# A change to a kernel

A Trainium2 kernel in raw Bass. Each change is traced through the code before it is run; then its result is given, and at the end why.

## The inputs

From the reference program:

~~~python
D_MODEL = 1024
BATCH = 1
SEQ = 512
DEPTH = 1
HEAD_DIM = 64
N_META = 16
BLOCK_Q = 128
PAD = BLOCK_Q - N_META
SEG_BLOCKS = 8
SUB = 64
RWKV_HEADS = 6
SB_HEADS = 5
FOX_HEADS = 5
RWKV_W = RWKV_HEADS * HEAD_DIM
SB_W = SB_HEADS * HEAD_DIM
FOX_W = FOX_HEADS * HEAD_DIM
DECAY_RANK = 64
ICLR_RANK = 64
N_BRANCH = 3
SHIFT_W = 3 * RWKV_W + DECAY_RANK + ICLR_RANK
REST_W = 3 * SB_W + 3 * FOX_W + FOX_HEADS + N_BRANCH * D_MODEL
D_IN = SHIFT_W + REST_W
N_GROUPS = 4
EXPERTS_PER_GROUP = 4
N_EXPERTS = N_GROUPS * EXPERTS_PER_GROUP
TOP_K = 2
D_EXPERT = 256
NORM_EPS = 1e-6
RWKV_LN_EPS = 64e-5
NEG_INF = -1e30
kernel_name = "hybrid_rwkv7_stickbreak_fox_hiermoe"
~~~

The reference program's inputs, by name, type and shape:

~~~text
x: float32 [1, 512, 1024]
meta_tokens: float32 [16, 1024]
norm1_g: float32 [1, 1024]
w_in: float32 [1, 1024, 6277]
rwkv_mu: float32 [1, 1280]
rwkv_w_up: float32 [1, 64, 384]
rwkv_w0: float32 [1, 384]
rwkv_a_up: float32 [1, 64, 384]
rwkv_a0: float32 [1, 384]
rwkv_k_k: float32 [1, 6, 64]
rwkv_k_a: float32 [1, 6, 64]
rwkv_r_k: float32 [1, 6, 64]
rwkv_ln_g: float32 [1, 384]
rwkv_ln_b: float32 [1, 384]
fox_f_b: float32 [1, 5]
fox_q_g: float32 [1, 64]
fox_k_g: float32 [1, 64]
w_p_rwkv: float32 [1, 384, 1024]
w_p_sb: float32 [1, 320, 1024]
w_p_fox: float32 [1, 320, 1024]
w_out: float32 [1, 1024, 1024]
norm2_g: float32 [1, 1024]
moe_wg: float32 [1, 1024, 4]
moe_bg: float32 [1, 4]
moe_we: float32 [1, 1024, 16]
moe_be: float32 [1, 16]
moe_w_gate: float32 [1, 16, 1024, 256]
moe_w_up: float32 [1, 16, 1024, 256]
moe_w_down: float32 [1, 16, 256, 1024]
~~~

## The kernel

This version passes the check below. Parts that the changes do not touch are left out, as marked.

~~~python
from contextlib import ExitStack
import concourse.bass as bass
from concourse import mybir
F32 = mybir.dt.float32
U32 = mybir.dt.uint32
I32 = mybir.dt.int32
ALU = mybir.AluOpType
ACT = mybir.ActivationFunctionType
AX = mybir.AxisListType.X
P = 128
D = 1024
DC = D // P
META = 16
SEQ = 512
L = META + SEQ
HALF = L // 2
NT = SEQ // P
HD = 64
RH, SH, FH = 6, 5, 5
RW, SW, FW = RH * HD, SH * HD, FH * HD
RC = RW // P
SHIFT_W = 3 * RW + 2 * HD
SC = SHIFT_W // P
# ... lines 24 to 35 left out
CH = 64
# ... lines 37 to 44 left out
LN_EPS = 64e-5
DECAY = 0.6065306597126334
NEG = -1e30
EARLY_GATES = 5
# ... lines 49 to 69 left out
    for e, last in LOADS:
# ... lines 71 to 74 left out
PLAN = weight_slots()
SLOT_OF = {e: s for e, s, _ in PLAN}
# ... lines 77 to 92 stand in the diff
                 wp_r, wp_s, wp_f, w_out, g2, wg, bg, we, be, m_gate, m_up, m_down, out):
    n2_dram = nc.dram_tensor("n2_rows", [SEQ, D], F32, kind="Internal").ap()
    f_dram = nc.dram_tensor("forget_rows", [FH, L], F32, kind="Internal").ap()
    with ExitStack() as ctx:
        def sb(name, shape, dt=F32):
            return ctx.enter_context(nc.sbuf_tensor(name, shape, dt))
        sems = {}
        def sem(name):
            if name not in sems:
                sems[name] = ctx.enter_context(nc.semaphore(name))
            return sems[name]
        ctx.enter_context(nc.allow_non_contiguous_dma("small parameter vectors"))
        ps = ctx.enter_context(nc.psum_tensor("ps", [P, 8, 512], F32))
        psf = ps[:].rearrange("p b n -> p (b n)")
        ident = sb("ident", [P, P])
# ... lines 108 to 116 stand in the diff
        lev_st = sb("lev_st", [P, 6, CH], U32)
        reset = sb("reset", [P, L])
# ... lines 119 to 134 left out
        stat = sb("stat", [P, 16])
        f_min = sb("f_min", [P, 4])
        f_sum = sb("f_sum", [P, 4])
        f_inv = sb("f_inv", [P, 2])
        h = sb("h", [P, NT, D])
        yT_all = sb("yT_all", [P, 9, SEQ])
        yT = [yT_all[:, 3 * i:3 * i + 3, :] for i in range(3)]
# ... lines 142 to 144 left out
        def carve(shape, dt=F32, start=None):
            if start is not None:
                at[0] = start
            n = 1
            for s in shape:
                n *= s
            v = arena[:, at[0]:at[0] + n]
            at[0] += n
            assert at[0] <= ARENA, at[0]
            if len(shape) == 2:
                v = v.rearrange("p (a b) -> p a b", a=shape[0])
            if len(shape) == 3:
                v = v.rearrange("p (a b c) -> p a b c", a=shape[0], b=shape[1])
            return v
        U = carve([SC, L + 1])
        QK = carve([10, L])
        QKV_flat = arena[:, SC * (L + 1):]
        V = carve([5, 2 * SW])
        flog = carve([5, FH])
        nT = carve([DC, L])
        base = at[0]
        At = carve([RC, L], start=base)
        Rt, Bt, Kt = carve([RC, L]), carve([RC, L]), carve([RC, L])
# ... lines 168 to 192 left out
        norm_rs = [tmp_shift[:, 1, :], arena[:, ta_at + DC * RING_W:ta_at + DC * RING_W + L]]
        assert DC * RING_W + L <= 2 * RC * L
# ... lines 195 to 213 stand in the diff
        gates_hi = carve([3 * DC - GATES_H - GATES_LO, SEQ])
        gates_lo = carve([GATES_LO, SEQ], start=0)
# ... lines 216 to 279 left out
        for i, (_, cols) in enumerate(pieces):
# ... lines 281 to 308 left out
        out_bank = lambda t, k: (2 if t == 0 else 4) + k
        def qchunk(kind, i, part):
# ... lines 311 to 320 stand in the diff
            def done(ins, s=chain):
                count[s] = count.get(s, 0) + 1
                ins.then_inc(sem(s), 1)
                eng.wait_ge(sem(s), count[s])
            return done
        @block.sync
        def _(sp):
# ... lines 328 to 338 left out
            par = sem("params_in")
            for dst, src in ((muc, mu.rearrange("(c p) -> p c", p=P)),
# ... lines 341 to 345 left out
                sp.dma_start(dst, src).then_inc(par, 16)
            for i in range(1, RING):
                load_piece(i)
            par = sem("g1_in")
            sp.wait_ge(par, 16)
            swapped = lambda z, i: z.rearrange("(c h p) -> h p c", h=2, p=HD)[1 - i]
            for dst, src in ((lgc[0:64], swapped(ln_g, 0)), (lgc[64:128], swapped(ln_g, 1)), (lbc[0:64], swapped(ln_b, 0)), (lbc[64:128], swapped(ln_b, 1)),
# ... lines 353 to 360 left out
                sp.dma_start(dst, src).then_inc(par, 16)
# ... lines 362 to 378 left out
            sp.wait_ge(sem("fill_psum"), 1 + last_group(N_SHIFT + 2))
            for n in range(EARLY_GATES):
# ... lines 381 to 387 stand in the diff
            for dc in range(DC):
                if dc == 1:
# ... lines 390 to 394 left out
                for i in range(2):
                    sp.dma_start(wpr[dc % 2][64 * i:64 * i + 64, 0:3, :], wp_r[:, cs].rearrange("(c h p) n -> h p c n", h=2, p=HD)[1 - i]).then_inc(s, 16)
                for b, w in ((1, wp_s), (2, wp_f)):
                    sp.dma_start(wpr[dc % 2][:, 3 * b:3 * b + 2, :], w[0:256, cs].rearrange("(c p) n -> p c n", p=P)).then_inc(s, 16)
                    lo = 64 * (b - 1)
                    sp.dma_start(wpr[dc % 2][lo:lo + 64, 3 * b + 2, :], w[256:320, cs]).then_inc(s, 16)
                if dc == 4:
                    sp.wait_ge(sem("proj_used"), GATES_H)
                    for t in range(NT):
# ... lines 404 to 411 stand in the diff
                sp.dma_start(w1[s][:, 0, :, :], m_gate[e, :, :].rearrange("(p c) n -> p c n", c=DC)).then_inc(sem(f"moe_w{s}"), 16)
                sp.dma_start(w1[s][:, 1, :, :], m_up[e, :, :].rearrange("(p c) n -> p c n", c=DC)).then_inc(sem(f"moe_w{s}"), 16)
            def expert_out(i):
                e, s, _ = PLAN[i]
# ... lines 416 to 464 left out
        def _(pool):
            done = follow(pool, "pool_chain")
            g = nc.gpsimd
            def masked(ap, fill_in, op, pattern, base_, mult, fill=0.0):
                done(g.memset(ap, fill_in))
                done(g.affine_select(out=ap, in_=ap, pattern=pattern, compare_op=op, fill=fill, base=base_,
                                     channel_multiplier=mult))
            done(g.memset(ident[:], 1.0))
# ... lines 473 to 487 stand in the diff
            done(g.memset(reset[:, 0:1], 0.0))
            done(g.memset(reset[:, META:L:CH], 0.0), "consts_ready")
# ... lines 490 to 505 left out
            done(g.iota(iota_f[:], [[1, P]], base=0, channel_multiplier=0, allow_small_or_imprecise_dtypes=True))
            done(g.iota(iota_row[:], [[1, NE]], base=0, channel_multiplier=0, allow_small_or_imprecise_dtypes=True))
# ... lines 508 to 519 stand in the diff
                q = slice(0, P) if m < 4 else slice(64, P)
                z = QK[q, 4 + m, :]
# ... lines 522 to 528 left out
            pool.wait_ge(sem("fcum_ready"), 1)
            g.dma_start(f_dram[:, :], fcum[0:FH, :]).then_inc(sem("f_rows"), 16)
            pool.wait_ge(sem("f_rows"), 16)
# ... lines 532 to 550 stand in the diff
            def sums_in(src, ids, s):
                g.indirect_dma_start(out=so_far[:, s, :], out_offset=None, in_=src[:, :],
                                     in_offset=bass.IndirectOffsetOnAxis(ap=ids, axis=0)).then_inc(sem(f"sum_in{s}"), 16)
            def final_rows(col, s):
                g.indirect_dma_start(out=out[:, :], out_offset=bass.IndirectOffsetOnAxis(ap=dest[:, col:col + 1], axis=0),
                                     in_=yo[s], in_offset=None, bounds_check=SEQ - 1, oob_is_err=False).then_inc(sem(f"y_out{s}"), 16)
            def rows_back(col, s):
                g.indirect_dma_start(out=out[:, :], out_offset=bass.IndirectOffsetOnAxis(ap=dest[:, col:col + 1], axis=0),
                                     in_=yo[s], in_offset=None, bounds_check=SEQ - 1, oob_is_err=False, compute_op=ALU.add).then_inc(sem(f"y_out{s}"), 16)
# ... lines 560 to 603 left out
        def _(act):
# ... lines 605 to 634 left out
            def group_out():
                f = out_n[0]
                out_n[0] += 1
                _, kind, j, i = groups[f]
# ... lines 639 to 670 left out
            for n, j in enumerate(chunk_at):
# ... lines 672 to 687 left out
                if n == 7:
                    act.wait_ge(sem("cum_ready"), RC)
# ... lines 690 to 753 left out
            for c in range(RC):
                act.wait_ge(sem("var_ready"), c + 1)
# ... lines 756 to 758 left out
            done(a.activation(fl[:, 0:20], fl[:, 0:20], ACT.Exp, scale=-1.0))
            done(a.activation(fl[0:16, 20:25], fl[0:16, 20:25], ACT.Exp, scale=-1.0))
# ... lines 761 to 805 stand in the diff
                done(a.activation(gate(n), gate(n), ACT.Sigmoid), "gate_ready")
            done(a.activation(stat[:, 8:9], stat[:, 0:1], ACT.Copy), "act_phase")
# ... lines 808 to 831 left out
            def hidden_T(t, s, slot_free):
# ... lines 833 to 835 left out
                a.activation(hT[:, s, :, :].rearrange("p c n -> p (c n)"), ps[:, 3, 0:2 * P], ACT.Copy).then_inc(sem("hT_ready"), 1)
# ... lines 837 to 841 left out
            def y_low(t, s, col, stores):
# ... lines 843 to 845 left out
                a.activation(yo[s][:, 0:512], ps[:, 4, :], ACT.Copy, scale=coef[:, col:col + 1]).then_inc(sem("y_low"), 1)
# ... lines 847 to 862 left out
        def _(dve):
            v = nc.vector
            done = follow(dve, "dve_chain")
            ts, tt, stt = v.tensor_scalar, v.tensor_tensor, v.scalar_tensor_tensor
# ... lines 867 to 893 left out
            r_, k_, v_ = U[:, 0:3, 1:], U[:, 3:6, 1:], U[:, 6:9, 1:]
# ... lines 895 to 906 left out
                done(v.tensor_tensor_scan(tc_[:, c, :], reset[:], ta[:, c, :], 0.0, ALU.mult, ALU.add), "cum_ready")
# ... lines 908 to 915 left out
            dve.wait_ge(sem("consts_ready"), 1)
# ... lines 917 to 950 left out
            def gate_logits(n):
                dve.wait_ge(sem("gate_psum"), n + 1)
                done(v.tensor_copy(gate(n), ps[:, gate_bank(n), :]), "gate_out")
            dve.wait_ge(sem("g1_in"), PARAMS_B)
            done(tt(rw[:], rw[:], g2c.rearrange("p (c a) -> p c a", a=1).broadcast_to([P, DC, NG + NE]), ALU.mult))
            dve.wait_ge(sem("consts_ready"), 2)
# ... lines 957 to 1010 left out
            done(tt(flog[0:16, 4, :], flog[0:16, 4, :], fb[0:16, :], ALU.add), "f_pre")
            dve.wait_ge(sem("act_phase"), 2)
# ... lines 1013 to 1025 stand in the diff
                    done(tt(y_, y_, var, ALU.mult))
                    done(ts(y_, y_, lgc[:, c - 1:c], lbc[:, c - 1:c], ALU.mult, ALU.add))
                    done(tt(y_, y_, tc_[:, c - 1, META:], ALU.add))
                    if c < RC:
# ... lines 1030 to 1118 stand in the diff
                    dve.wait_ge(sem("gate_ready"), n + 1)
                    dve.wait_ge(sem("proj_psum"), n + 1)
# ... lines 1121 to 1125 left out
            def residual(t, k):
# ... lines 1127 to 1129 left out
                cols = slice(512 * k, 512 * k + 512)
# ... lines 1131 to 1217 left out
            def y_final(t, s, ss, col):
                for k, landed_, s_ in ((0, "down_low", "y_low"), (1, "down_psum", "y_high")):
                    dve.wait_ge(sem(landed_), t + 1)
                    cols = slice(512 * k, 512 * k + 512)
# ... lines 1222 to 1288 left out
        def _(pe):
            mm = nc.tensor.matmul
            tr = nc.tensor.transpose
# ... lines 1292 to 1351 left out
            for i in range(N_SHIFT):
                if i >= 1:
                    pe.wait_ge(slot_sem(i), landed[i])
                for j in range(2):
# ... lines 1356 to 1361 left out
                    if n == 5:
                        pe.wait_ge(sem("consts_ready"), 1)
# ... lines 1364 to 1368 left out
            def qkv_products():
                for f, (i, kind, j, k) in enumerate(groups):
# ... lines 1371 to 1377 left out
                    for c in range(DC):
                        if kind == "tail":
                            k0, r = KT[k]
# ... lines 1381 to 1386 left out
                        else:
                            nw = pieces[i][1][0][1]
                            k0, r = KT[k]
# ... lines 1390 to 1397 left out
            def gate_products():
                for n in range(3 * DC):
                    pe.wait_ge(sem(f"tile_in{n % 4}"), 16 * (n // 4 + 2))
                    if n >= 2:
                        pe.wait_ge(sem("gate_out"), n - 1)
# ... lines 1403 to 1408 left out
            def fill(count):
                for _ in range(count):
                    next(gate_steps, None)
# ... lines 1412 to 1416 left out
            pe.wait_ge(sem("act_phase"), 1)
            pe.wait_ge(sem("dve_phase"), 1)
            pe.wait_ge(sem("head_out"), 2 * RC)
            pe.wait_ge(sem("fill_out"), 2)
            pe.wait_ge(sem("consts_ready"), 2)
            quads = [slice(0, 64), slice(64, 128)]
            half = lambda q, n=CH: slice(CH * q, CH * q + n)
            def meta_units(bank, w, lhs, rhs, m, k=CH, start=True, stop=True):
                for p in range(RC):
                    for q in range(2):
                        ins = mm(ps[half(q, m), bank, p * w:(p + 1) * w], lhs(half(q, k), p), rhs(half(q, k), p), start=start, stop=stop, skip_group_check=not (start and stop))
                return ins
            mfill = dict(META_FILL)
            mrow = lambda z, n: (lambda q, p: z[q, p, 0:n])
            mid = lambda q, p: ident2[q, :]
# ... lines 1432 to 1438 stand in the diff
            msq = lambda z: mrow(z, META)
            for lv in range(1, 4):
# ... lines 1441 to 1444 left out
                meta_units(4, META, msq(mNT), msq(mT), META, META).then_inc(sem("H_psum"), 1)
# ... lines 1446 to 1449 left out
                meta_units(0, META, msq(mH), msq(mTT), META, META).then_inc(sem("G_psum"), 1)
# ... lines 1451 to 1453 left out
            meta_units(5, CH, msq(mTT), mrow(mAKV, CH), META, META).then_inc(sem("w2_psum"), 1)
# ... lines 1455 to 1472 left out
            idq = lambda r, c: ident2[r, :]
# ... lines 1474 to 1480 left out
            for p in range(RC):
                cm = lambda z: (lambda r, c: z[r, p, META + c * CH:META + (c + 1) * CH])
                um = lambda z: (lambda r, c: z[r, c, :])
                vsrc = lambda r, c: U[r, 6 + p, 1 + META + c * CH:1 + META + (c + 1) * CH]
# ... lines 1485 to 1488 left out
                side_by_side((7, cm(At), cm(Bt), 0, 0), (0, cm(Bt), cm(At), 0, 1)).then_inc(sem("n_psum"), 1)
                if p >= 1:
                    pe.wait_ge(sem("affine_ready"), 3 * p)
# ... lines 1492 to 1498 stand in the diff
                    pe.wait_ge(sem("T_ready"), 4 + 6 * p + lv)
                    side_by_side((5, um(NTm), um(Tm), 0, 1), (7, *extra[lv - 1], 0, 0)).then_inc(sem("H_psum"), 1)
# ... lines 1501 to 1517 left out
                side_by_side((5, um(TTm), um(AtT), 1, 0), (7, cm(Bt), idq, 0, 0)).then_inc(sem("w1_psum"), 1)
# ... lines 1519 to 1533 left out
            for c in range(NCH):
                for p in range(RC):
# ... lines 1536 to 1542 left out
                    for q in range(2):
                        ins = mm(ps[half(1 - q), 5 + p, c * CH:(c + 1) * CH], state[half(q), :], body(Rt, p)[half(q), c, :], start=True, stop=True)
# ... lines 1545 to 1621 stand in the diff
                        pe.wait_ge(sem("tail_scores"), gi + 1)
                    ins = mm(psf[:, o + k0:o + k1], QK[q64, cq, qs], QK[q64, ck, k0:k1], start=True, stop=True)
# ... lines 1624 to 1652 stand in the diff
            for dc in range(DC):
                pe.wait_ge(sem(f"late{dc % 2}"), LATE_IN + 16 * 6 * (dc // 2 + 1))
                bank = lambda b: (0, 1, 2, 3, 4, 5)[(n + b) % 6]
                for b in range(3):
# ... lines 1657 to 1663 stand in the diff
                        ins.then_inc(sem("proj_psum"), 1)
                for k in range(2):
                    for b in (1, 2):
                        rs = slice(64 * (b - 1), 64 * b)
                        cols = slice(256 * k, 256 * k + 256)
# ... lines 1669 to 1837 left out
~~~

## The check

Each version is built for the chip and then run in the instruction-level simulator with its race detector on. The run must end, and the outputs must be finite and agree with the reference within bounds. A version can fail by a data race, a semaphore race, a deadlock, NaN or inf, wrong values, a read of memory that it has not written, or a refusal by the build. The simulator fills memory that was never written with NaN and refuses most reads of bytes that still belong to an earlier tile.

## Change 1, to the kernel above

~~~diff
--- before.py
+++ after.py
@@ -77,16 +77,15 @@
 TURN_OF = {e: 1 + sum(z == s for _, z, _ in PLAN[:i]) for i, (e, s, _) in enumerate(PLAN)}
 SLOT0_LOADS = sum(s == 0 for _, s, _ in PLAN)
 KT = [(128 * i, min(128, L - 128 * i)) for i in range(5)]
-SB_GROUPS = [(0, 1), (2, 3), (4,)]
-SB_N = [min(SEQ, L - k0) for k0, _ in KT]
-SB_COL = (0, 0, 0, SB_N[2], SB_N[2] + SB_N[3])
-SB_W = (SB_N[0], SB_N[1], SB_N[2] + SB_N[3] + SB_N[4])
-SB_FILL = ((12, 6, 6, 8), (12, 6, 6, 8), (6, 3, 3, 4))
-FOX_GROUPS = [(0, 1), (2, 3), (4,)]
+SB, FOX = "sb", "fox"
+GROUPS = [((SB, 0), (SB, 1)), ((SB, 2), (SB, 3)), ((SB, 4), (FOX, 4)), ((FOX, 0), (FOX, 1)), ((FOX, 2), (FOX, 3))]
+SB_UNITS, FOX_FIRST = 3 * NT, 2 * NT
 FOX_N = [META + P * (i + 1) for i in range(NT)]
 FOX_AT = [sum(FOX_N[:i]) for i in range(NT + 1)]
-FOX_FILL = ((2, 3, 2), (2, 3, 2), (1, 2, 1))
-FOX_UNITS = [(g, i) for g in range(len(FOX_GROUPS)) for i in range(NT)]
+UNIT_FILL = ((2, 3, 1), (2, 4, 2), (3, 4, 2), (2, 4, 1))
+UNITS = [(g, i) for g in range(len(GROUPS)) for i in range(NT)]
+NU = len(UNITS)
+heads_of = lambda u, kind: [(j, hh) for j, (k_, hh) in enumerate(GROUPS[UNITS[u][0]]) if k_ == kind]
 GATES_H = 8
 GATES_LO = 10
 def hybrid_layer(nc, x, meta, g1, w_in, mu, w_up, w0, a_up, a0, k_k, k_a, r_k, ln_g, ln_b, f_b, q_g, k_g,
@@ -108,9 +107,8 @@
         ones = sb("ones", [P, P])
         head_ones = sb("head_ones", [P, P])
         tri_lt = sb("tri_lt", [P, P])
-        tri_sb = sb("tri_sb", [P, P])
-        neg_ones = sb("neg_ones", [P, P])
         ident2 = sb("ident2", [P, CH])
+        centre2 = sb("centre2", [P, CH])
         strict_st = sb("strict_st", [P, CH])
         incl_st = sb("incl_st", [P, CH])
         lev_ts = sb("lev_ts", [P, 6, CH], U32)
@@ -195,19 +193,9 @@
         mask_tmp = yT[0][:, 0, 0:6 * CH].rearrange("p (a b) -> p a b", a=6)
         fbias = carve([FH, FOX_AT[NT]], start=base)
         fcum = carve([L])
-        s_a = carve([2, 2 * SEQ])
-        carve([64])
-        key_tile = carve([4 * sum(SB_W)])
-        starts = [2 * sum(SB_W[:b]) for b in range(4)]
-        s_b = [key_tile[:, starts[b]:starts[b + 1]].rearrange("p (j n) -> p j n", j=2) for b in range(3)]
-        s_c = [key_tile[:, starts[3] + starts[b]:starts[3] + starts[b + 1]].rearrange("p (j n) -> p j n", j=2) for b in range(3)]
-        of_tile = lambda z, i: z[min(i, 2)][0:KT[i][1], :, SB_COL[i]:SB_COL[i] + SB_N[i]]
-        p_f = key_tile[:, 0:4 * L].rearrange("p (a j n) -> p a j n", a=2, j=2)
-        pT = key_tile[:, 4 * L:4 * L + 4 * 5 * P].rearrange("p (a j k n) -> p a j k n", a=2, j=2, k=5)
-        assert 4 * L + 4 * 5 * P <= 4 * sum(SB_W)
-        later_flat = yT[2].rearrange("p a n -> p (a n)")
-        later_0 = later_flat[:, 0:2 * SB_N[1]].rearrange("p (j n) -> p j n", j=2)
-        later_1 = later_flat[:, 2 * SB_N[1]:2 * SB_N[1] + 2 * SB_N[2]].rearrange("p (j n) -> p j n", j=2)
+        s_e = carve([2, 2 * L]).rearrange("p a (j n) -> p a j n", j=2)
+        p_f = carve([2, 2 * L]).rearrange("p a (j n) -> p a j n", j=2)
+        pT = carve([4, 5 * P]).rearrange("p (a j) (k n) -> p a j k n", a=2, k=5)
         gate_w = carve([4, DC, P])
         early_w = yT_all[:, 3:9, :].rearrange("p a n -> p (a n)").rearrange("p (s c n) -> p s c n", s=EARLY_SLOTS, c=DC)
         weights_of_gate = lambda n: early_w[:, n % EARLY_SLOTS, :, :] if n < EARLY_GATES else gate_w[:, (n + 1) % 4, :, :]
@@ -311,10 +299,13 @@
             if i < 4:
                 return {"sb": 0, "fox": 4}[kind] + 2 * part + i // 2, 64 * (i % 2)
             return 8 + part, {"sb": 0, "fox": 64}[kind]
-        def sticks(b, nh):
-            return ps[:, 2 * b:2 * b + nh, 0:SB_W[b]]
-        def stick(i, j):
-            return ps[0:KT[i][1], 2 * min(i, 2) + j, SB_COL[i]:SB_COL[i] + SB_N[i]]
+        def scores_of(u, j0, nh):
+            n = FOX_N[UNITS[u][1]]
+            stride = 512 if n <= 512 else n
+            o = 1536 * (u % 2) + stride * j0
+            return psf[:, o:o + nh * stride].rearrange("p (j n) -> p j n", j=nh)[:, :, 0:n]
+        def weights_of(u, j0, nh):
+            return p_f[:, u % 2, j0:j0 + nh, 0:FOX_N[UNITS[u][1]]]
         block = ctx.enter_context(nc.Block())
         def follow(eng, chain):
             count = {}
@@ -381,7 +372,7 @@
                 gate_weights(n)
             sp.wait_ge(sem("dve_phase"), 2)
             sp.wait_ge(sem("act_phase"), 2)
-            sp.wait_ge(sem("ln_psum"), 2 * RC)
+            sp.wait_ge(sem("ln_psum"), RC)
             for n in range(EARLY_GATES, 3 * DC):
                 gate_weights(n)
             sp.wait_ge(sem("dve_phase"), 3)
@@ -404,8 +395,8 @@
                         sp.dma_start(h[:, t, :], x[t * P:(t + 1) * P, :]).then_inc(sem(f"tile_in{t}"), 16)
                 if dc == 1:
                     sp.wait_ge(sem("dve_phase"), 4)
-                    sp.wait_ge(sem("act_phase"), 4)
-                    sp.wait_ge(sem("of_psum"), len(FOX_UNITS))
+                    sp.wait_ge(sem("act_phase"), 3)
+                    sp.wait_ge(sem("of_psum"), NU)
                     sp.dma_start(wout[:], w_out.rearrange("(c p) n -> p c n", p=P)).then_inc(sem("wout_in"), 16)
             def expert_in(i):
                 e, s, _ = PLAN[i]
@@ -473,15 +464,14 @@
             done(g.affine_select(out=ident[:], in_=ident[:], pattern=[[1, P]], compare_op=ALU.is_equal, fill=0.0, base=0,
                                  channel_multiplier=-1), "ident_ready")
             done(g.memset(ones[:], 1.0))
-            done(g.memset(neg_ones[:], -1.0))
             masked(tri_lt[:], 1.0, ALU.is_gt, [[1, P]], 0, -1)
-            masked(tri_sb[:], -1.0, ALU.is_ge, [[-1, P]], 0, 1)
             done(g.memset(head_ones[:], 0.0))
             for i in range(2):
                 done(g.memset(head_ones[64 * i:64 * i + 64, 64 * i:64 * i + 64], 1.0))
             for i in range(2):
                 q = slice(64 * i, 64 * i + 64)
                 masked(ident2[q, :], 1.0, ALU.is_equal, [[1, CH]], 0, -1)
+                done(g.tensor_scalar(centre2[q, :], ident2[q, :], 1.0 / HD, None, ALU.subtract))
                 masked(strict_st[q, :], 1.0, ALU.is_gt, [[1, CH]], 0, -1)
                 masked(incl_st[q, :], 1.0, ALU.is_ge, [[1, CH]], 0, -1)
             done(g.memset(reset[:], 1.0))
@@ -508,12 +498,10 @@
             done(g.iota(fall_row[:], [[-1, NE]], base=NE, channel_multiplier=0, allow_small_or_imprecise_dtypes=True))
             done(g.iota(dump_id[:], [[0, 1]], base=SEQ + 1, channel_multiplier=1, allow_small_or_imprecise_dtypes=True))
             done(g.iota(choice_id[:], [[SEQ, 2], [P, NT]], base=1, channel_multiplier=1, allow_small_or_imprecise_dtypes=True), "consts_ready")
-            def before_query(i, nh):
-                r = KT[i][1]
-                q0 = META if i == 0 else 0
-                a = of_tile(s_c, i)[:, 0:nh, 0:r - q0]
-                g.affine_select(out=a, in_=a, pattern=[[0, nh], [1, r - q0]], compare_op=ALU.is_gt, fill=0.0, base=q0,
-                                channel_multiplier=-1).then_inc(sem("A_ready"), 1)
+            pool.wait_ge(sem("cum_ready"), RC)
+            done(g.memset(reset[:], 1.0))
+            done(g.affine_select(out=reset[:, L - P - META:L], in_=reset[:, L - P - META:L], pattern=[[-1, P + META]], compare_op=ALU.is_gt, fill=0.0,
+                                 base=META - 1, channel_multiplier=1), "consts_ready")
             pool.wait_ge(sem("rs_ready"), RC + 1)
             done(g.tensor_tensor(qg8, qg8, kgc, ALU.mult))
             for m in range(6):
@@ -532,19 +520,20 @@
             for i in range(NT):
                 src = f_dram[:, 0:FOX_N[i]].rearrange("(a h) n -> a h n", a=1).broadcast_to([P, FH, FOX_N[i]])
                 g.dma_start(fbias[:, :, FOX_AT[i]:FOX_AT[i + 1]], src).then_inc(sem("f_rows"), 16)
-            pool.wait_ge(sem("f_rows"), 16 * (NT + 1))
-            for i in range(NT):
+            def causal_bias(i):
                 d = fbias[:, :, FOX_AT[i + 1] - P:FOX_AT[i + 1]]
                 g.affine_select(out=d, in_=d, pattern=[[0, FH], [-1, P]], compare_op=ALU.is_ge, fill=NEG, base=0,
                                 channel_multiplier=1).then_inc(sem("consts_ready"), 1)
-            for gi, grp in enumerate(SB_GROUPS):
-                pool.wait_ge(sem("A_exp"), 3 * gi + 1)
-                for i in (2, 3, 4):
-                    before_query(i, len(grp))
-                pool.wait_ge(sem("A_exp"), 3 * gi + 2)
-                before_query(1, len(grp))
-                pool.wait_ge(sem("A_exp"), 3 * gi + 3)
-                before_query(0, len(grp))
+            for u in range(SB_UNITS):
+                pool.wait_ge(sem("A_exp"), u + 1)
+                nh = len(heads_of(u, SB))
+                a = p_f[:, u % 2, 0:nh, FOX_N[UNITS[u][1]] - P - META:FOX_N[UNITS[u][1]]]
+                g.affine_select(out=a, in_=a, pattern=[[0, nh], [-1, P + META]], compare_op=ALU.is_gt, fill=0.0, base=META,
+                                channel_multiplier=1).then_inc(sem("A_ready"), 1)
+                if u == NT - 1:
+                    pool.wait_ge(sem("f_rows"), 16 * (NT + 1))
+                if u >= NT - 1 and u < 2 * NT - 1:
+                    causal_bias(u - NT + 1)
             def rows_in(col, s):
                 g.indirect_dma_start(out=xg[s], out_offset=None, in_=n2_dram[:, :],
                                      in_offset=bass.IndirectOffsetOnAxis(ap=idx[:, col:col + 1], axis=0)).then_inc(sem(f"xg_in{s}"), 16)
@@ -761,45 +750,51 @@
             done(a.activation(fl[:, 0:20], fl[:, 0:20], ACT.Ln, bias=1.0))
             done(a.activation(fl[0:16, 20:25], fl[0:16, 20:25], ACT.Ln, bias=1.0), "f_ready")
             act.wait_ge(sem("dve_phase"), 2)
-            act.wait_ge(sem("ln_psum"), 2 * RC)
+            act.wait_ge(sem("ln_psum"), RC)
             act.wait_ge(sem("fnorm_done"), 6)
-            u = 0
-            for gi, grp in enumerate(SB_GROUPS):
-                nh = len(grp)
-                for b in (2, 1, 0):
-                    act.wait_ge(sem("z_psum"), u + 2 if gi >= 1 and b == 2 else u + 1)
-                    if u >= 2:
-                        act.wait_ge(sem("sp_ready"), u - 1)
-                    e = s_a[:, u % 2, 0:nh * SB_W[b]].rearrange("p (j n) -> p j n", j=nh)
-                    done(a.activation(e, sticks(b, nh), ACT.Abs))
-                    done(a.activation(e, e, ACT.Exp, scale=-1.0))
-                    done(a.activation(e, e, ACT.Ln, bias=1.0), "l_ready")
-                    u += 1
-                if gi >= 1:
-                    act.wait_ge(sem("o_psum"), gi)
-                for k, b in enumerate((2, 1, 0)):
-                    act.wait_ge(sem("w_psum"), 3 * gi + k + 1)
-                    done(a.activation(s_c[b][:, 0:nh, :], sticks(b, nh), ACT.Exp), "A_exp")
-            done(a.activation(stat[:, 8:9], stat[:, 0:1], ACT.Copy), "act_phase")
-            act.wait_ge(sem("dve_phase"), 3)
-            def probabilities(u):
-                gi, i = FOX_UNITS[u]
-                act.wait_ge(sem("m_ready"), u + 1)
-                for j in range(len(FOX_GROUPS[gi])):
+            def softplus_part(u):
+                hs = heads_of(u, SB)
+                if not hs:
+                    return
+                act.wait_ge(sem("s_ready"), u + 1)
+                if u >= 2:
+                    act.wait_ge(sem("sp_ready"), u - 1)
+                e = s_e[:, u % 2, 0:len(hs), 0:FOX_N[UNITS[u][1]]]
+                done(a.activation(e, scores_of(u, 0, len(hs)), ACT.Abs))
+                done(a.activation(e, e, ACT.Exp, scale=-1.0))
+                done(a.activation(e, e, ACT.Ln, bias=1.0), "l_ready")
+            def weights(u):
+                fx = heads_of(u, FOX)
+                if fx:
+                    act.wait_ge(sem("m_ready"), u - FOX_FIRST + 1)
+                for j, _ in fx:
                     c = 2 * (u % 2) + j
-                    z = p_f[:, u % 2, j, 0:FOX_N[i]]
+                    z = p_f[:, u % 2, j, 0:FOX_N[UNITS[u][1]]]
                     ins = a.activation(z, z, ACT.Exp, scale=-1.0, bias=f_min[:, c:c + 1], accum_out=f_sum[:, c:c + 1])
-                    done(ins, "p_ready" if j == len(FOX_GROUPS[gi]) - 1 else "act_chain")
-            probabilities(0)
-            for u, (gi, i) in enumerate(FOX_UNITS):
-                if len(FOX_GROUPS[gi]) == 2:
-                    act.wait_ge(sem("pT_psum"), u + 1)
-                    if u >= 2:
-                        act.wait_ge(sem("of_psum"), u - 1)
-                    a.activation(pT[:, u % 2, 1, 0:i + 1, :], ps[:, 3 * (u % 2) + 1, 0:(i + 1) * P].rearrange("p (k n) -> p k n", n=P), ACT.Copy).then_inc(sem("pTs_ready"), 1)
-                if u + 1 < len(FOX_UNITS):
-                    probabilities(u + 1)
-            act.wait_ge(sem("pT_psum"), len(FOX_UNITS))
+                    done(ins, "p_ready" if j == fx[-1][0] else "act_chain")
+                if u < SB_UNITS:
+                    act.wait_ge(sem("r_ready"), u + 1)
+                    z = weights_of(u, 0, len(heads_of(u, SB)))
+                    done(a.activation(z, z, ACT.Exp), "A_exp")
+            softplus_part(0)
+            weights(0)
+            softplus_part(1)
+            for u, (gi, i) in enumerate(UNITS):
+                b0, cols = 3 * (u % 2), slice(i * P, (i + 1) * P)
+                act.wait_ge(sem("pT_psum"), u + 1)
+                if u >= 2:
+                    act.wait_ge(sem("of_psum"), u - 1)
+                a.activation(pT[:, u % 2, 1, 0:i + 1, :], ps[:, b0 + 1, 0:(i + 1) * P].rearrange("p (k n) -> p k n", n=P), ACT.Copy).then_inc(sem("pTs_ready"), 1)
+                act.wait_ge(sem("of_psum"), u + 1)
+                if gi == 2:
+                    done(a.activation(yT[1][0:64, 2, cols], ps[0:64, b0 + 2, 256:256 + P], ACT.Copy))
+                    done(a.activation(yT[2][64:128, 2, cols], ps[64:128, b0 + 2, 256:256 + P], ACT.Copy), "of_used")
+                else:
+                    done(a.activation(yT[1][:, gi, cols] if gi < 2 else yT[2][:, gi - 3, cols], ps[:, b0 + 2, 256:256 + P], ACT.Copy), "of_used")
+                if u + 1 < NU:
+                    weights(u + 1)
+                if u + 2 < NU:
+                    softplus_part(u + 2)
             done(a.activation(stat[:, 8:9], stat[:, 0:1], ACT.Copy), "act_phase")
             for n in range(3 * DC):
                 act.wait_ge(sem("gate_out"), n + 1)
@@ -1013,13 +1008,8 @@
             gate_logits(1)
             for c in range(RC + 1):
                 if c < RC:
-                    dve.wait_ge(sem("ln_psum"), 2 * c + 2)
-                    mean, var, sq, y_ = (z[:, c, 0:SEQ] for z in (Bt, Kt, At, yT[0]))
-                    done(ts(mean, ps[:, 0, :], 1.0 / HD, None, ALU.mult))
-                    done(tt(sq, mean, mean, ALU.mult))
-                    done(stt(var, ps[:, 1, :], 1.0 / HD, sq, ALU.mult, ALU.subtract), "ln_used")
-                    done(ts(var, var, 0.0, LN_EPS, ALU.max, ALU.add), "var_ready")
-                    done(tt(y_, y_, mean, ALU.subtract))
+                    dve.wait_ge(sem("ln_psum"), c + 1)
+                    done(ts(Kt[:, c, 0:SEQ], ps[:, 6 + c % 2, :], 1.0 / HD, LN_EPS, ALU.mult, ALU.add), "var_ready")
                 if c >= 1:
                     var, y_ = Kt[:, c - 1, 0:SEQ], yT[0][:, c - 1, :]
                     dve.wait_ge(sem("rs_ready"), RC + 6 + c)
@@ -1030,89 +1020,73 @@
                         gate_logits(c + 1)
             done(v.memset(stat[:, 13:14], 0.0), "dve_phase")
             dve.wait_ge(sem("fcum_psum"), 1)
-            done(v.tensor_tensor_scan(fcum[0:FH, :], ones[0:FH, 0:1].broadcast_to([FH, L]), psf[0:FH, 0:L], 0.0, ALU.mult, ALU.add), "fcum_ready")
+            done(v.tensor_tensor_scan(fcum[0:FH, :], ones[0:FH, 0:1].broadcast_to([FH, L]), psf[0:FH, 2048:2048 + L], 0.0, ALU.mult, ALU.add), "fcum_ready")
             for n in range(RC + 1, EARLY_GATES):
                 gate_logits(n)
-            dve.wait_ge(sem("ln_psum"), 2 * RC)
+            dve.wait_ge(sem("ln_psum"), RC)
             dve.wait_ge(sem("fnorm_done"), 6)
-            u = 0
             gates_out, steps = EARLY_GATES, 0
-            for gi, grp in enumerate(SB_GROUPS):
-                nh = len(grp)
-                if gi >= 1:
-                    dve.wait_ge(sem("w_psum"), 3 * gi)
-                for b in (2, 1, 0):
-                    dve.wait_ge(sem("l_ready"), u + 1)
-                    done(stt(s_b[b][:, 0:nh, :], sticks(b, nh), 0.0, s_a[:, u % 2, 0:nh * SB_W[b]].rearrange("p (j n) -> p j n", j=nh), ALU.max, ALU.add))
-                    for i in ((2, 3, 4) if b == 2 else (b,)):
-                        r = KT[i][1]
-                        q0 = META if i == 0 else 0
-                        z = of_tile(s_b, i)[:, 0:nh, 0:r - q0]
-                        done(tt(z, z, tri_lt[0:r, q0:r].rearrange("p (a n) -> p a n", a=1).broadcast_to([r, nh, r - q0]), ALU.mult),
-                             *(["sp_ready"] if i in (0, 1, 4) else []))
-                    if b == 2:
-                        s2_, s3_, s4_ = (of_tile(s_b, i)[:, 0:nh, :] for i in (2, 3, 4))
-                        d = SB_N[2] - SB_N[3]
-                        done(v.tensor_copy(later_1[:, 0:nh, 0:d], s2_[:, :, 0:d]))
-                        done(tt(later_1[:, 0:nh, d:], s2_[:, :, d:], s3_, ALU.add))
-                        z = later_1[0:KT[4][1], 0:nh, SB_N[2] - SB_N[4]:]
-                        done(tt(z, z, s4_, ALU.add))
-                    if b == 1:
-                        s1_ = of_tile(s_b, 1)[:, 0:nh, :]
-                        d = SB_N[1] - SB_N[2]
-                        done(v.tensor_copy(later_0[:, 0:nh, 0:d], s1_[:, :, 0:d]))
-                        done(tt(later_0[:, 0:nh, d:], s1_[:, :, d:], later_1[:, 0:nh, :], ALU.add))
-                    u += 1
-                steps += sum(SB_FILL[gi])
-                while gates_out < EARLY_GATES + steps // DC:
+            def gates_until(steps):
+                nonlocal gates_out
+                while gates_out < min(3 * DC, EARLY_GATES + steps // DC):
                     gate_logits(gates_out)
                     gates_out += 1
-                dve.wait_ge(sem("o_psum"), gi + 1)
-                rows = 64 * nh
-                done(v.tensor_copy(yT[1][0:rows, gi, :], ps[0:rows, 4, :]), "sb_used")
-            done(v.memset(stat[:, 13:14], 0.0), "dve_phase")
-            dve.wait_ge(sem("act_phase"), 3)
-            steps = DC * (gates_out - EARLY_GATES)
-            dve.wait_ge(sem("consts_ready"), NT + 2)
-            def biased(u):
-                gi, i = FOX_UNITS[u]
-                nh, n = len(FOX_GROUPS[gi]), FOX_N[i]
-                stride = 512 if n <= 512 else n
-                dve.wait_ge(sem("s_ready"), u + 1)
+            def later_keys(u):
+                hs, n = heads_of(u, SB), FOX_N[UNITS[u][1]]
+                dve.wait_ge(sem("l_ready"), u + 1)
                 if u >= 2:
                     dve.wait_ge(sem("pT_psum"), u - 1)
-                for j, hh in enumerate(FOX_GROUPS[gi]):
+                z, w = scores_of(u, 0, len(hs)), weights_of(u, 0, len(hs))
+                done(stt(w, z, 0.0, s_e[:, u % 2, 0:len(hs), 0:n], ALU.max, ALU.add), "sp_ready")
+                for j, _ in hs:
+                    back = p_f[:, u % 2, j, 0:n][:, ::-1]
+                    done(v.tensor_tensor_scan(back, reset[:, L - n:L][:, ::-1], back, 0.0, ALU.mult, ALU.add))
+                done(tt(w, z, w, ALU.subtract), "r_ready")
+            def biased(u):
+                fx, i = heads_of(u, FOX), UNITS[u][1]
+                n = FOX_N[i]
+                dve.wait_ge(sem("s_ready"), u + 1)
+                dve.wait_ge(sem("pT_psum"), u - 1)
+                for j, hh in fx:
                     c = 2 * (u % 2) + j
-                    o = 1536 * (u % 2) + stride * j
-                    ins = v.tensor_tensor_reduce(p_f[:, u % 2, j, 0:n], psf[:, o:o + n], fbias[:, hh, FOX_AT[i]:FOX_AT[i + 1]], -1.0, -NEG, ALU.add, ALU.min,
+                    ins = v.tensor_tensor_reduce(p_f[:, u % 2, j, 0:n], scores_of(u, j, 1)[:, 0, :], fbias[:, hh, FOX_AT[i]:FOX_AT[i + 1]], -1.0, -NEG, ALU.add, ALU.min,
                                                  f_min[:, c:c + 1])
-                    done(ins, "m_ready" if j == nh - 1 else "dve_chain")
-            biased(0)
-            for u, (gi, i) in enumerate(FOX_UNITS):
-                nh, n, nk, par = len(FOX_GROUPS[gi]), FOX_N[i], i + 1, u % 2
-                dve.wait_ge(sem("p_ready"), u + 1)
-                done(v.reciprocal(f_inv[:, 0:nh], f_sum[:, 2 * par:2 * par + nh]))
-                z = p_f[:, par, 0:nh, 0:n]
+                    done(ins, "m_ready" if j == fx[-1][0] else "dve_chain")
+            def normalised(u):
+                fx = heads_of(u, FOX)
+                j0, nh, n = fx[0][0], len(fx), FOX_N[UNITS[u][1]]
+                dve.wait_ge(sem("p_ready"), u - FOX_FIRST + 1)
+                c = 2 * (u % 2) + j0
+                done(v.reciprocal(f_inv[:, 0:nh], f_sum[:, c:c + nh]))
+                z = weights_of(u, j0, nh)
                 done(tt(z, z, f_inv[:, 0:nh].rearrange("p (j a) -> p j a", a=1).broadcast_to([P, nh, n]), ALU.mult), "pn_ready")
-                if u + 1 < len(FOX_UNITS):
-                    biased(u + 1)
+            dve.wait_ge(sem("consts_ready"), 3)
+            later_keys(0)
+            for u, (gi, i) in enumerate(UNITS):
+                par, b0, nk, fill_ = u % 2, 3 * (u % 2), i + 1, UNIT_FILL[i]
                 dve.wait_ge(sem("pT_psum"), u + 1)
                 if u >= 2:
                     dve.wait_ge(sem("of_psum"), u - 1)
-                done(v.tensor_copy(pT[:, par, 0, 0:nk, :], ps[:, 3 * par, 0:nk * P].rearrange("p (k n) -> p k n", n=P)))
-                v.tensor_copy(pT[0:16, par, 0:nh, nk, :], ps[0:16, 3 * par + 2, 0:nh * P].rearrange("p (j n) -> p j n", n=P)).then_inc(sem("pTs_ready"), 1)
-                steps += sum(FOX_FILL[gi][0:2])
-                while gates_out < min(3 * DC, EARLY_GATES + steps // DC):
-                    gate_logits(gates_out)
-                    gates_out += 1
-                steps += FOX_FILL[gi][2]
-                dve.wait_ge(sem("of_psum"), u + 1)
-                lo = 64 if nh == 1 else 0
-                done(v.tensor_copy(yT[2][lo:P, gi, i * P:(i + 1) * P], ps[lo:P, 3 * par + 2, 256:256 + P]), "of_used")
+                done(v.tensor_copy(pT[:, par, 0, 0:nk, :], ps[:, b0, 0:nk * P].rearrange("p (k n) -> p k n", n=P)))
+                v.tensor_copy(pT[0:META, par, :, nk, 0:META], ps[0:META, b0 + 2, 0:2 * META].rearrange("p (j n) -> p j n", j=2)).then_inc(sem("pTs_ready"), 1)
+                gates_until(steps + fill_[0] + fill_[1])
+                steps += sum(fill_)
+                if u + 1 == FOX_FIRST:
+                    dve.wait_ge(sem("consts_ready"), NT + 3)
+                if u + 1 < NU:
+                    if u + 1 >= FOX_FIRST:
+                        biased(u + 1)
+                    if u + 1 < SB_UNITS:
+                        later_keys(u + 1)
+                    if u + 2 == SB_UNITS:
+                        done(v.memset(stat[:, 13:14], 0.0), "dve_phase")
+                    gates_until(steps + UNIT_FILL[UNITS[u + 1][1]][0])
+                    if u + 1 >= FOX_FIRST:
+                        normalised(u + 1)
             done(v.memset(stat[:, 13:14], 0.0), "dve_phase")
             for n in range(gates_out, 3 * DC):
                 gate_logits(n)
-            dve.wait_ge(sem("of_psum"), len(FOX_UNITS))
+            dve.wait_ge(sem("of_psum"), NU)
             n = 0
             for dc in range(DC):
                 for b in range(3):
@@ -1432,7 +1406,7 @@
             meta_units(4, META, mrow(At, CH), mrow(Bt, META), CH)
             meta_units(6, META, mrow(Bt, CH), mrow(At, META), CH)
             meta_units(0, META, mrow(Kt, CH), mrow(At, META), CH)
-            meta_units(7, CH, lambda q, p: U[q, 6 + p, 1:1 + CH], mid, CH)
+            meta_units(7, CH, lambda q, p: U[q, 6 + p, 1:1 + CH], lambda q, p: centre2[q, :], CH)
             meta_units(5, CH, mrow(Kt, CH), mid, CH)
             meta_units(1, CH, mrow(Bt, CH), mid, CH).then_inc(sem("n_psum"), 1)
             fill_qkv(mfill["gram"])
@@ -1492,7 +1466,7 @@
                     pe.wait_ge(sem("y0_ready"), p)
                 side_by_side((4, cm(Bt), cm(At), 0, 0), (6, cm(At), idq, 0, 1)).then_inc(sem("nt_psum"), 1)
                 fill_qkv(TURN_FILL)
-                extra = ((cm(Kt), cm(At)), (vsrc, idq), (cm(Kt), cm(Rt)), (cm(Kt), idq), (cm(Bt), cm(Rt)))
+                extra = ((cm(Kt), cm(At)), (vsrc, lambda r, c: centre2[r, :]), (cm(Kt), cm(Rt)), (cm(Kt), idq), (cm(Bt), cm(Rt)))
                 for lv in range(1, 6):
                     if lv >= 2:
                         pe.wait_ge(sem("x_out"), 3 + 6 * p + lv - 1)
@@ -1545,77 +1519,20 @@
                     if c == NCH - 1:
                         ins.then_inc(sem("y_psum"), 1)
                 fill(1)
-            fill(4)
-            pe.wait_ge(sem("act_phase"), 2)
-            for c in range(RC):
-                if c >= 1:
-                    pe.wait_ge(sem("ln_used"), c)
-                for q, z in enumerate((yT[0], Rt)):
-                    mm(ps[:, q, :], head_ones[:], z[:, c, 0:SEQ], start=True, stop=True).then_inc(sem("ln_psum"), 1)
-                fill((3, DC - 1)[c] if c < 2 else 0)
-            fill(DC)
-            pe.wait_ge(sem("ln_used"), RC)
-            pe.wait_ge(sem("f_ready"), 1)
-            for i, (k0, r) in enumerate(KT):
-                ins = tr(psf[0:FH, k0:k0 + r], flog[0:r, i, :], ident[0:r, 0:r])
-            ins.then_inc(sem("fcum_psum"), 1)
-            for gi, grp in enumerate(SB_GROUPS):
-                nh, room = len(grp), SB_FILL[gi]
-                for i in (2, 3, 4, 1, 0) if gi == 0 else (1, 2, 3, 4, 0):
-                    k0, n = KT[i][0], SB_N[i]
-                    if gi >= 1 and i == 2:
-                        pe.wait_ge(sem("sb_used"), gi)
-                    if (gi, i) == (0, 0):
-                        pe.wait_ge(sem("fcum_ready"), 1)
-                    if (gi, i) == (0, 1):
-                        pe.wait_ge(sem("gate_out"), EARLY_GATES)
-                    for j, hh in enumerate(grp):
-                        cq, bq = qchunk("sb", hh, 0)
-                        ck, _ = qchunk("sb", hh, 1)
-                        q64 = slice(bq, bq + 64)
-                        keys = QKV_flat[q64, ck * L + k0:ck * L + k0 + P]
-                        o = ps[:, 2 * min(i, 2) + j, SB_COL[i]:SB_COL[i] + n]
-                        ins = mm(o, keys, QK[q64, cq, L - n:L], start=(i <= 2), stop=False, skip_group_check=True)
-                    if i in (0, 1, 4):
-                        ins.then_inc(sem("z_psum"), 1)
-                fill(room[0])
-                def minus_later(i):
-                    r, n = KT[i][1], SB_N[i]
-                    for j in range(nh):
-                        ins = mm(stick(i, j), tri_sb[0:r, 0:r], of_tile(s_b, i)[:, j, :], start=False, stop=(i == 4), skip_group_check=True)
-                        if i < 2:
-                            ins = mm(stick(i, j)[:, n - SB_N[i + 1]:n], neg_ones[:, 0:r], (later_0, later_1)[i][:, j, :], start=False, stop=True, skip_group_check=True)
-                        for i2 in range(i + 1, 5) if i >= 2 else ():
-                            r2, n2_ = KT[i2][1], SB_N[i2]
-                            ins = mm(stick(i, j)[:, n - n2_:n], neg_ones[0:r2, 0:r], of_tile(s_b, i2)[:, j, :], start=False, stop=(i2 == 4), skip_group_check=True)
-                    return ins
-                for k, tiles in enumerate(((2, 3, 4), (1,), (0,))):
-                    pe.wait_ge(sem("sp_ready"), 3 * gi + k + 1)
-                    for i in tiles:
-                        ins = minus_later(i)
-                    ins.then_inc(sem("w_psum"), 1)
-                    fill(room[k + 1])
-                for k, tiles in enumerate(((2, 3, 4), (1,), (0,))):
-                    pe.wait_ge(sem("A_ready"), 5 * gi + 3 + k)
-                    for i in tiles:
-                        r, n = KT[i][1], SB_N[i]
-                        for j, hh in enumerate(grp):
-                            ins = mm(ps[64 * j:64 * j + 64, 4, SEQ - n:], V[0:r, i, hh * HD:(hh + 1) * HD], of_tile(s_c, i)[:, j, :], start=(i == 2), stop=(i == 0), skip_group_check=True)
-                ins.then_inc(sem("o_psum"), 1)
             def scores(u):
-                gi, i = FOX_UNITS[u]
-                grp, n = FOX_GROUPS[gi], FOX_N[i]
+                gi, i = UNITS[u]
+                grp, n = GROUPS[gi], FOX_N[i]
                 stride = 512 if n <= 512 else n
                 qs = slice(META + i * P, META + (i + 1) * P)
                 if u == 1:
-                    pe.wait_ge(sem("dve_phase"), 3)
+                    pe.wait_ge(sem("gate_out"), EARLY_GATES)
+                    pe.wait_ge(sem("fcum_ready"), 1)
                 if u >= 2:
                     pe.wait_ge(sem("of_used"), u - 1)
-                parts = [(0, 512, n), (0, 0, 512), (1, n - 32, n), (1, 0, n - 32)] if n > 512 else [(0, 0, n), (1, 0, n)]
-                for j, k0, k1 in parts[0:len(parts) if len(grp) == 2 else len(parts) // 2]:
-                    hh = grp[j]
-                    cq, bq = qchunk("fox", hh, 0)
-                    ck, _ = qchunk("fox", hh, 1)
+                for j, k0, k1 in [(0, 512, n), (0, 0, 512), (1, n - 32, n), (1, 0, n - 32)] if n > 512 else [(0, 0, n), (1, 0, n)]:
+                    kind, hh = grp[j]
+                    cq, bq = qchunk(kind, hh, 0)
+                    ck, _ = qchunk(kind, hh, 1)
                     q64 = slice(bq, bq + 64)
                     o = 1536 * (u % 2) + stride * j
                     if n > 512 and (j, k0) == (1, 0):
@@ -1624,29 +1541,47 @@
                     if k0 == 512:
                         ins.then_inc(sem("tail_scores"), 1)
                 ins.then_inc(sem("s_ready"), 1)
-            NU = len(FOX_UNITS)
             scores(0)
-            for u, (gi, i) in enumerate(FOX_UNITS):
-                grp, room, b0 = FOX_GROUPS[gi], FOX_FILL[gi], 3 * (u % 2)
+            fill(4)
+            pe.wait_ge(sem("act_phase"), 2)
+            for c in range(RC):
+                if c >= 1:
+                    pe.wait_ge(sem("var_ready"), c)
+                mm(ps[:, 6 + c % 2, :], head_ones[:], Rt[:, c, 0:SEQ], start=True, stop=True).then_inc(sem("ln_psum"), 1)
+                fill((3, DC - 1)[c] if c < 2 else 0)
+            fill(DC)
+            pe.wait_ge(sem("var_ready"), RC)
+            pe.wait_ge(sem("f_ready"), 1)
+            for i, (k0, r) in enumerate(KT):
+                ins = tr(psf[0:FH, 2048 + k0:2048 + k0 + r], flog[0:r, i, :], ident[0:r, 0:r])
+            ins.then_inc(sem("fcum_psum"), 1)
+            for u, (gi, i) in enumerate(UNITS):
+                grp, room, b0 = GROUPS[gi], UNIT_FILL[i], 3 * (u % 2)
                 fill(room[0])
                 if u + 1 < NU:
                     scores(u + 1)
                 fill(room[1])
-                pe.wait_ge(sem("pn_ready"), u + 1)
-                for j in range(len(grp)):
+                if u < SB_UNITS:
+                    pe.wait_ge(sem("A_ready"), u + 1)
+                if u >= FOX_FIRST:
+                    pe.wait_ge(sem("pn_ready"), u - FOX_FIRST + 1)
+                for j in range(2):
                     for k in range(i + 1):
                         tr(ps[:, b0 + j, k * P:(k + 1) * P], p_f[:, u % 2, j, k * P:(k + 1) * P], ident[:])
-                for j in range(len(grp)):
-                    ins = tr(ps[0:16, b0 + 2, j * P:(j + 1) * P], p_f[:, u % 2, j, (i + 1) * P:(i + 1) * P + 16], ident[:])
+                for j in range(2):
+                    ins = mm(ps[0:META, b0 + 2, j * META:(j + 1) * META], p_f[:, u % 2, j, (i + 1) * P:(i + 1) * P + META], ident[:, P - META:P], start=True, stop=True)
                 ins.then_inc(sem("pT_psum"), 1)
                 fill(room[2])
-                pe.wait_ge(sem("pTs_ready"), sum(len(FOX_GROUPS[g_]) for g_, _ in FOX_UNITS[:u + 1]))
+                pe.wait_ge(sem("pTs_ready"), 2 * (u + 1))
                 for k in range(i + 2):
-                    r = P if k <= i else 16
-                    for j, hh in enumerate(grp):
-                        row = 64 * j if len(grp) == 2 else 64
-                        vs = slice(SW + hh * HD, SW + (hh + 1) * HD)
-                        ins = mm(ps[row:row + 64, b0 + 2, 256:256 + P], V[0:r, k, vs], pT[0:r, u % 2, j, k, :], start=(k == 0), stop=(k == i + 1), skip_group_check=True)
+                    last = k == i + 1
+                    for j, (kind, hh) in enumerate(grp):
+                        o = ps[64 * j:64 * j + 64, b0 + 2, 256:256 + P]
+                        v0 = (0 if kind == SB else SW) + hh * HD
+                        if last:
+                            ins = mm(o[:, P - META:P], V[0:META, k, v0:v0 + HD], pT[0:META, u % 2, j, k, 0:META], start=False, stop=True, skip_group_check=True)
+                        else:
+                            ins = mm(o, V[:, k, v0:v0 + HD], pT[:, u % 2, j, k, :], start=(k == 0), stop=False, skip_group_check=True)
                 ins.then_inc(sem("of_psum"), 1)
             fill(8 * 3 * DC)
             n = 0
@@ -1657,7 +1592,7 @@
                     if n + b >= 6:
                         pe.wait_ge(sem("proj_used"), n + b - 5)
                     if (dc, b) == (0, 2):
-                        pe.wait_ge(sem("dve_phase"), 4)
+                        pe.wait_ge(sem("of_used"), NU)
                     for c in range(3 if b == 0 else 2):
                         ins = mm(ps[:, bank(b), :], wpr[dc % 2][:, 3 * b + c, :], yT[b][:, c, :], start=(c == 0), stop=(b == 0 and c == 2), skip_group_check=(b > 0))
                     if b == 0:
~~~

### Trace

1. Hunks in order.
- Constants: `GROUPS` mixes SB and FOX; 5 groups × 4 = 20 `UNITS`; `SB_UNITS`=12, `FOX_FIRST`=8; `UNIT_FILL`.
- Tiles: `tri_sb`, `neg_ones` go; `centre2` comes.
- Arena: `s_e`, `p_f`, `pT` replace `s_a`, `key_tile`, `later_*`; `gate_w` moves.
- `scores_of`, `weights_of`: views of PSUM banks 0–2 / 3–5 and of `p_f`.
- SP: `ln_psum` RC, `act_phase` 3, `of_psum` NU.
- Pool: `centre2`, `reset` rewritten, `causal_bias`, `A_ready` per unit.
- ACT: `softplus_part`, `weights`, `of_used` evacuations.
- DVE: shorter LN, `later_keys`, `biased`, `normalised`; fcum at column 2048.
- PE: `centre2` operands, early `scores(0)`, LN in banks 6/7, merged unit loop, new final wait.

2. Arena. `FOX_AT[4]` = 144+272+400+528 = 1344, so `fbias` takes 6720 and `fcum` 528, both as before. `s_e` is 2·2·528 = 2112, equal to the old `s_a` 2048 plus its pad of 64. `p_f` (2112) and `pT` (2560) therefore start where they started. The old `key_tile` was 5376 against 4672 now, so `gate_w` starts 704 words lower. The total shrinks. Later `gate_w` loads wait for `dve_phase` 2, `act_phase` 2 and `ln_psum` RC, after the RWKV buffers. Where `wpr` lies is left out.

3. Is `s_e` free when `dve_phase` reaches 3? It rises at `u + 2 == SB_UNITS`, u=10, just after `later_keys(11)`, whose `stt` is the last reader; its ACT writer ended before `l_ready` 12. `fcum` was read by Pool before `consts_ready` 7, which DVE waited for at u=7. `act_phase` has one increment fewer, matching SP's 3.

4. LN. `centre2` is identity minus 1/64 per 64-row half; `v^T·centre2` removes the mean over the head's channels. The state path is linear in v, so y has zero mean and `sq/HD + LN_EPS` is its variance. Banks 6, 7, 6: chunk 2 waits `var_ready` 2. The y banks 5–7 are covered by `act_phase` 2. Gate 5 follows `pe.wait_ge(sem("var_ready"), RC)`.

5. Could `scores(0)` disturb anything, placed before `act_phase` 2? n=144, so it writes columns 0–143 of banks 0 and 1 and reads SB chunks of `QK`, which Pool's norm (chunks 4–9) does not touch. Who last read banks 0/1 and who evacuated those `QK` chunks is left out. `scores(1)` uses banks 3/4 and waits `gate_out` 5 and `fcum_ready`; fcum's banks 4/5 are then free, as is bank 2, which the tail of unit 0 uses.

6. `reset`. Pool waits `cum_ready` RC, after the DVE scans. The last 144 columns keep 1 where 15+p−c > 0, so the zero falls first at c=15+p, the last key strictly before query 16+p. The reversed scan restarts there and sums softplus inclusively backward; `z − sum` is the log weight. Pool's select keeps c < 16+p. Invalid entries are finite beforehand and become 0. Slices end at L for every n, so 144, 272, 400 and 528 align. `done(...)` separates each DVE read after write. The reversed step −1 has support in the Trainium skill, which lists step ±1 among Vector access patterns; printed lines do not show the builder's slicing.

7. Tail keys. The last 16 are visible only to queries 112–127. `mm(..., ident[:, P - META:P])` gives out[m,n] = p[112+n, tail m], a 16×16 block per head. Its product is added only to the last 16 output columns, where k=0 set the bits. Both copies are out by `pTs_ready` 2(u+1), and the later `start` clears only bits in bank b0+2, not the finished tail blocks' data, so it loses nothing.

8. Counters. `consts_ready`: 1, 2, reset 3, biases 4–7 at u=3..6; DVE waits 3 and NT+3=7. `m_ready`, `p_ready`, `pn_ready` start at u=8 with offset 8. `A_ready`, `r_ready`, `A_exp` have 12 each. `tail_scores` rises once per group. `of_used` rises once per unit, the gi=2 pair included, only on the second copy.

9. Deadlock? First trip: `softplus_part(0)`, `later_keys(0)`, `weights(0)`, Pool, PE transposes, both copies, `of_psum` 1, `of_used` 1, then `scores(2)`. Middle, u=8: ACT's `weights(9)` gives `p_ready` before waiting `r_ready`, and DVE runs `later_keys(9)` before `normalised(9)`. Last, u=19: no `scores(20)`. Gate n needs n−1 drained. Before blocking, DVE drains 5+floor(a/8); PE needs at most 4+floor((a+3)/8). Total fill 5·30=150 is below 152. No cycle.

10. Overwrites. `p_f[u%2]` waits `pT_psum` u−1; `pT` waits `of_psum` u−1; `s_e` waits `sp_ready` u−1; `scores(u)` waits `of_used` u−1. Transposes over the score banks come after `A_ready`/`pn_ready`, behind all score readers. `yT[1]`, over early gate weights, is written after gate 5's wait. Projection waits `of_used` NU before `yT[2]`.

11. Group 2, u=11, n=528: SB occupies columns 0–527 and FOX 528–1055 of the half, so both touch its middle bank. ACT's Abs and DVE's `biased(11)` both wait `s_ready` 12. Are those two reads ordered? DVE also waits `pT_psum` 11, which rests on `A_exp` 11, and that precedes Abs in ACT's program; no line makes `biased(11)` wait for `l_ready` 12. The Trainium skill says two engines reading one bank and quadrant together collide. In time, Abs follows `A_exp` 11 and `s_ready` 12 directly, whereas DVE first needs Pool's select, eight transposes or more and a copy. The words differ, and both are reads. It remains a possible bank conflict, not a certain one. Units with n ≤ 512 keep the heads in separate banks.

12. Weighing: arithmetic, counts and overwrites close. The riskiest access is the shared middle bank at u=11; `biased(11)` is kept late by `dve.wait_ge(sem("pT_psum"), u + 1)` at u=10, though without a formal order against Abs. Next is the early `scores(0)`, whose predecessors are unseen. The forecast is a pass, with a data race the main alternative.

Verdict before the run: it passes the check (chance of passing: 66 in 100).

### Result

The version failed with a data race.

~~~text
PsumBankConflict: PSUM bank conflict (core 0): DVE READ(ps) and the earlier Activation READ(ps) both use PSUM bank 4, partitions 0-31, and nothing orders them: the earlier instruction is Activation instruction #235 and engine DVE is only synchronized with Activation instructions through #234.
Prior Instruction I-1575 : ACT Activation wait:S[sp_ready]>=10 out=[dt.float32@arena_set+26323:[[41100, 128], [1, 528]]] in=[dt.float32@ps_set+1536:[[4096, 128], [1, 528]], 0, 1, 0] func=ActivationFunctionType.Abs  update:S[act_chain]++1
Current Instruction I-2710 : DVE TENSOR_TENSOR_REDUCE_ADD_MIN wait:S[pT_psum]>=10 out=[dt.float32@arena_set+28963:[[41100, 128], [1, 528]], dt.float32@f_min_set+3:[[4, 128], [1, 1]]] in=[dt.float32@ps_set+2064:[[4096, 128], [1, 528]], dt.float32@arena_set+24211:[[41100, 128], [1, 528]], 1000000000000000000000000000000, -1] isa_opcode=174 verify=True op_name=TENSOR_TENSOR_REDUCE_ADD_MIN rd1_en=True subdim=0 shape=CustomDveShape.TTSS imm2=0.0 row=1 perf_max=0 stateful=False 
~~~

## Trying a fix

Step 11 found it: I-1575 is Abs of u=11, reading from `ps` 1536, and I-2710 is `biased(11)`, reading from 2064. Both touch bank 4, and `pT_psum` 10 leaves them unordered. DVE needs `l_ready` 12 first; only u=11 mixes kinds with n above 512.

~~~diff
--- before.py
+++ after.py
@@ -1047,4 +1047,6 @@
                 n = FOX_N[i]
                 dve.wait_ge(sem("s_ready"), u + 1)
+                if u < SB_UNITS:
+                    dve.wait_ge(sem("l_ready"), u + 1)
                 dve.wait_ge(sem("pT_psum"), u - 1)
                 for j, hh in fx:
~~~

The increment `l_ready` 12 comes from the Ln behind Abs in `softplus_part(11)`, so it orders the two bank reads. ACT issues that part before `weights(11)`, which alone needs `m_ready` 4, and `later_keys(11)` already waits for the same count, so no cycle appears. No count or space changes. What remains is a fault hidden behind this one, in the early `scores(0)`, the reversed scans or the left-out lines. Chance of passing: 85 in 100.

The patched version passed the check.

The run confirms that the wait closes the conflict and hides no second fault in the simulator; it was not run on a chip. It cures the fault, but for u=8 to 10, whose heads use separate banks, and past Abs, it gives up overlap of `biased` with ACT's Exp and Ln.

## Why change 1 failed

The deciding rule stands in the message and in the Trainium skill: two engines in one PSUM bank and quadrant need an order between them, reads against reads and distinct words included. A wait that reaches ACT's instruction just before Abs gives none.

Before the change the two kinds ran in separate phases, and DVE's `dve.wait_ge(sem("act_phase"), 3)` put all of ACT's stick-breaking reads before the first `biased`.

Whether the two reads would overlap in time on a chip was not tested.

The trace in hindsight. Step 11 found the exact pair and said that "no line makes `biased(11)` wait for `l_ready` 12". It then let likely timing stand in for order, with a wrong count: at u=10, i=2 gives six transposes and two matmuls, not "eight transposes or more". It called the result "a possible bank conflict, not a certain one" and leaned on "both are reads", although it had just cited the skill's rule on collisions. The check looks for an ordering path, so the missing edge is itself the failure.

Step 12 compounds this: the wait that it quotes reaches back only to `A_exp` 11, which precedes Abs in ACT's program. The printed order, `biased(u + 1)` before `later_keys(u + 1)`, showed it. The forecast should have been a failure by data race. The patched version keeps that order and adds the one missing wait, and its pass leaves the early `scores(0)` and the reversed scans, which were open risks, without a fault in this check. The counts rechecked in steps 2, 6, 8 and 9 hold: `fbias` 6720, the restart at c=15+p, the counter offset of 8, and fill 150.

To carry over. When two engines access one PSUM bank and quadrant, reads included, find the path of waits that orders one access after the other, in either direction. Heads packed at a stride that is not a whole bank can share a bank, so check those. A wait that reaches only the instruction before an access does not order that access, however late the other engine probably arrives.
